# A change to a kernel

A Trainium2 kernel in Tile. Each change is traced through the code before it is run; then its result is given, and at the end why.

## The inputs

From the reference program:

~~~python
D_MODEL = 1024
BATCH = 1
SEQ = 256
DEPTH = 2
D_SSM = D_MODEL // 2
SSM_GROUP = 16
SSM_GROUPS = D_SSM // SSM_GROUP
SSM_STATE = 64
DT_MIN = 1e-3
DT_MAX = 1e-1
D_ATTN = D_MODEL - D_SSM
HEAD_DIM = 64
N_HEADS = D_ATTN // HEAD_DIM
MOBA_BLOCK = 256
MOBA_TOPK = 3
Q_CHUNK = 32
REL_BUCKETS = 32
REL_MAX_DIST = 128
CONV_WIDTH = 31
D_CONV = D_MODEL
FFN_HIDDEN = 2816
FFN_CONV_WIDTH = 3
N_EVEN = (DEPTH + 1) // 2
N_ODD = DEPTH // 2
EPS = 1e-6
_first_inputs = first_inputs
_narrow_inputs = first_inputs
GRID_W = 64
CTX_LEN = 256
N_MIXERS = 2
N_MLA = (DEPTH + 1) // 2
N_HYENA = DEPTH // 2
MLA_HEADS = 16
QK_NOPE = 64
QK_ROPE = 32
QK_DIM = QK_NOPE + QK_ROPE
V_HEAD = 64
Q_LORA = 512
KV_LORA = 256
ROPE_THETA = 10000.0
Q_BLOCK = 128
HY_BANDS = 16
HY_POS_DIM = 1 + 2 * HY_BANDS
HY_FILTER_HIDDEN = 64
HY_DECAY_SLOW = math.log(100.0) / 1.5
HY_DECAY_FAST = math.log(100.0) / 0.3
HY_FILTER_INIT = 0.02
D_FF = 2816
F32 = jnp.float32
_drawn_inputs = setup_inputs
def setup_inputs(seed=0):
    out = dict(first_inputs(seed))
    for name, value in second_inputs(seed + 1).items():
        if name != "x":
            out[name + "_2"] = value
    return out
def setup_inputs(seed=0):
    import zlib
    import numpy as np
    out = dict(_drawn_inputs(seed))
    spreads = {}
    factors = {'ctx_2': 8.0,
     'c_ctx_2': 8.0,
     'mod_b_2': 8.0,
     'norm_mix_g_2': 8.0,
     'norm_ffn_g_2': 22.964,
     'mla_w_dq_2': 8.0,
     'mla_g_q_2': 8.0,
     'mla_w_uq_2': 8.0,
     'mla_w_dkv_2': 6.514,
     'mla_g_kv_2': 8.0,
     'mla_w_uk_2': 8.0,
     'mla_w_uv_2': 6.418,
     'mla_w_o_2': 6.906,
     'hy_b_in_2': 8.0,
     'hy_conv_b_2': 8.0,
     'hy_f_b1_2': 4.041,
     'hy_f_freq1_2': 8.0,
     'hy_f_b2_2': 3.249,
     'hy_f_freq2_2': 8.0,
     'hy_decay_2': 4.539,
     'hy_b_out_2': 64.0,
     'ffn_conv_b_2': 61.019}
    for name, (base, spread) in spreads.items():
        noise = np.random.default_rng([zlib.crc32(name.encode()), seed]).standard_normal(out[name].shape)
        drawn = base * np.exp(spread * noise) if base else spread * noise
        out[name] = jnp.asarray(drawn.astype(out[name].dtype))
    for name, factor in factors.items():
        out[name] = (out[name] * factor).astype(out[name].dtype)
    return out
~~~

## The kernel

This version passes the check below. Parts that the changes do not touch are left out, as marked.

~~~python
import itertools
import math
from contextlib import ExitStack, contextmanager, nullcontext
from functools import partial
import numpy as np
import concourse.bass as bass
import concourse.tile as tile
from concourse import mybir
F32 = mybir.dt.float32
F32R = mybir.dt.float32r
I32 = mybir.dt.int32
AF = mybir.ActivationFunctionType
# ... lines 13 to 15 left out
P = 128
# ... lines 17 to 22 left out
TWO_PI = 2.0 * math.pi
# ... lines 24 to 38 left out
def constants():
# ... lines 40 to 46 left out
    ang = 2 * np.pi * (((2 * f[:, None] + 1) * t[None, :]) % 1024) / 1024
    c["hy_fre"], c["hy_fim"] = kt(np.cos(ang)), kt(np.sin(ang))
    ang = 2 * np.pi * (((2 * f[:, None] + 1) * (2 * t[None, :128] + 1)) % 2048) / 2048
# ... lines 50 to 54 left out
    ang = 2 * np.pi * (((2 * f[:, None] + 1) * (2 * t[None, :] + 1)) % 1024) / 1024
    cosm, sinm = np.cos(ang), np.sin(ang)
    f, n = np.arange(32), np.arange(32)
    ang = 2 * np.pi * (((2 * f[:, None] + 1) * (2 * n[None, :] + 1)) % 256) / 256
# ... lines 59 to 65 left out
    for n in (256, 64):
        ang = 2 * np.pi * (((2 * np.arange(n // 2)[:, None] + 1) * tau[None, :]) % (2 * n)) / (2 * n)
# ... lines 68 to 72 left out
    wpos = (2.0 * math.pi * np.arange(T, dtype=f32) / T).astype(f32)
# ... lines 74 to 86 left out
    cs, sn = np.cos(an).astype(np.float64).T, np.sin(an).astype(np.float64).T
# ... lines 88 to 121 left out
def pack(inp):
# ... lines 123 to 140 left out
    for nm in ("ssm_a_re", "ssm_a_im"):
        add(nm, i[nm][0].reshape(16, 2, 64).transpose(1, 2, 0).reshape(P, 16))
    ld = np.broadcast_to(i["ssm_log_dt"][0].reshape(16, 2, 1), (16, 2, 64))
    add("ssm_log_dt", ld.transpose(1, 2, 0).reshape(P, 16))
    for nm in ("ssm_b_re", "ssm_b_im"):
        add(nm, i[nm][0].reshape(16, 2, 64, 16).transpose(1, 2, 0, 3).reshape(P, 256))
    for nm in ("ssm_c_re", "ssm_c_im"):
        add(nm, i[nm][0].reshape(16, 2, 16, 64).transpose(1, 3, 0, 2).reshape(P, 256))
# ... lines 149 to 160 left out
    for nm in ("cm_b_in", "cm_dw_b", "cm_ln_g", "cm_ln_b", "cm_b_out"):
        add(nm, col(i[nm][0]))
# ... lines 163 to 181 left out
    for j, nm in enumerate(("hy_f_b1_2", "hy_f_freq1_2", "hy_f_b2_2", "hy_f_freq2_2")):
        h64[:64, j] = h64[64:, j] = i[nm][0]
# ... lines 184 to 236 left out
class Front:
    late, blocks = 5, 12
    def __init__(self, net, x, layer, gain, sh):
        self.net, self.x, self.layer, self.gain, self.sh = net, x, layer, gain, sh
        self.n, self.rest, self.held, self.r = 0, [], [], None
    def chunk(self, k):
# ... lines 243 to 246 left out
        if k == self.late:
# ... lines 248 to 251 left out
            s2 = self.sh[:, :, None].to_broadcast([P, DC, 2])
            net.split(self.zh[:, :, T:], self.zl[:, :, T:], s2)
        for k in ks:
            x, zh, zl = self.x[:, k, :], self.zh[:, k, :T], self.zl[:, k, :T]
            nc.scalar.activation(zh, x, AF.Copy, scale=self.g[:, k : k + 1])
            nc.vector.scalar_tensor_tensor(zl, x, self.g[:, k : k + 1], zh.bitcast(F32), op0=ALU.mult, op1=ALU.subtract)
# ... lines 258 to 269 left out
    def block(self, ps, wh, wl, evac):
# ... lines 271 to 274 left out
        if self.n == 0 or self.n == self.spread:
            with net.tc.issue_after(net.last.ins):
                r = next(self.stats)
# ... lines 278 to 285 left out
        for ps, evac in self.held:
# ... lines 287 to 292 left out
        self.held = []
        ks, self.rest = self.rest[:1], self.rest[1:]
        if ks:
            net.scaled(self.x, ks, self.r, self.g, self.sh, self.hi, self.lo)
class Net:
# ... lines 298 to 309 left out
        self.per = e(tc.tile_pool(name="per", bufs=1, reuse_waits="tile"))
        self.raw = e(tc.tile_pool(name="raw", bufs=5, reuse_waits="tile"))
        self.raws = [(self.raw, "raw")]
        self.mraw = e(tc.tile_pool(name="mraw", bufs=3, reuse_waits="tile"))
        self.hip = e(tc.tile_pool(name="hip", bufs=3, reuse_waits="tile"))
        self.lop = e(tc.tile_pool(name="lop", bufs=3, reuse_waits="tile"))
        self.tmp = e(tc.tile_pool(name="tmp", bufs=3, reuse_waits="tile"))
        self.ps = e(tc.tile_pool(name="ps", bufs=1, reuse_waits="tile", space=bass.MemoryType.PSUM))
        self.dram = e(tc.tile_pool(name="dram", bufs=1, reuse_waits="tile", space=bass.MemoryType.DRAM))
    def parall(self, name):
        t, w = next((t, w) for t, w in zip((self.p0, self.p1, self.p2), self.where) if name in w)
# ... lines 321 to 324 left out
    def banks(self, **rings):
        with self.tc.tile_pool(name="bk", bufs=1, reuse_waits="tile", space=bass.MemoryType.PSUM) as p:
            self.bk = p, rings
            yield
# ... lines 329 to 335 left out
        return self.ps.tile([P, 512], F32, name="sx", tag="sx", bufs=1)
    def t(self, shape, ring, bufs=None, dt=F32, pool=None):
        bufs = bufs or {"e": 4, "n": 5}.get(ring, 3)
# ... lines 339 to 342 left out
    def split(self, hi, lo, src):
        nc = self.nc
        nc.scalar.activation(hi, src, AF.Copy)
        return nc.vector.tensor_tensor(lo, src, hi.bitcast(F32), op=ALU.subtract)
# ... lines 347 to 349 left out
            return self.raw.tile([P, 1024], F32, name="raw")
# ... lines 351 to 353 left out
    def wsplit(self, src):
        nc = self.nc
        _, k, m = src.shape
        raw = self.room()
        nc.sync.dma_start(raw[:, : k * m].rearrange("p (k m) -> p k m", m=m), src)
        hi = self.hip.tile([P, 1024], F32R, name="hi")
# ... lines 360 to 406 left out
    def reduce_arg(self, out, x, shape, name, pool):
# ... lines 408 to 410 left out
        nc.vector.tensor_scalar(k, k, MAGIC, None, op0=ALU.subtract)
# ... lines 412 to 414 left out
        nc.vector.tensor_scalar(out, out, math.pi, -math.pi, op0=ALU.min, op1=ALU.max)
    def row(self, j):
        c = self.per.tile([P, D], F32, name="crow")
        self.nc.sync.dma_start(c, self.d["c_rows"][j : j + 1, :].to_broadcast([P, D]))
        self.nc.scalar.activation(c, c, AF.Silu)
        return c
    def dotted_with(self, layer, a, b, row, out):
        nc = self.nc
        for u in range(a, b):
            w = self.mraw.tile([P, D], F32, name="mraw")
# ... lines 425 to 429 left out
            yield
    def vectors(self, names):
        cs = self.per.tile([P, DC, 43], F32, name="cs")
        self.nc.vector.memset(cs, 0.0)
        for j, nm in enumerate(names):
            self.nc.scalar.activation(cs[:, :, 11 + 12 * j], self.parall(nm), AF.Silu)
        return cs
    def modulation(self, layer, blocks, cs, outs):
# ... lines 438 to 443 left out
        def product(g, wt, src, last=False):
            nc.tensor.matmul(acc[g * 32 : g * 32 + 32, :], wt, src, start=(g not in begun), stop=last)
            begun.add(g)
        n = 0
        for b in blocks:
            for k0 in range(0, 8, 2):
# ... lines 450 to 457 left out
                if k0 % 4 and n < 8 * len(blocks):
                    yield
# ... lines 460 to 466 left out
        for j, out in enumerate(outs):
# ... lines 468 to 472 left out
        yield
# ... lines 474 to 479 left out
    def dot(self):
        if next(self.dots[0][1], self) is self:
# ... lines 482 to 484 left out
    def step(self):
        if next(self.pending[0][1], self) is self:
# ... lines 487 to 500 left out
    def fill(self, n, after=None):
# ... lines 502 to 509 left out
    def behind(self, steps):
        with self.tc.issue_after(self.last.ins):
            return next(steps, steps) is not steps
# ... lines 513 to 517 left out
    def sums(self, st, c0, sq):
        for t in range(2):
            for i, q in enumerate(sq):
# ... lines 521 to 523 left out
    def rsqrt(self, v, n=2):
        nc = self.nc
        y, u = (self.t([P, n], nm + (str(n) if n > 2 else "")) for nm in ("ny", "nu"))
# ... lines 527 to 533 left out
    def spread(self, r, y):
        for t in range(2):
            self.nc.tensor.matmul(r[:, t * P : (t + 1) * P], y[:, t : t + 1].to_broadcast([P, P]), self.ident,
                                  start=True, stop=True)
    def stats(self, sq, dim):
# ... lines 539 to 543 left out
        yield last
        r = self.sx()
        self.spread(r, y)
        yield r[:, :T]
    def rstd(self, sq, dim, before=0, behind=0):
        steps = self.stats(sq, dim)
        self.fill(before, self.last)
        self.fill(behind, next(steps))
        return next(steps)
    def stats2(self, sq, sq2, r1):
# ... lines 554 to 563 left out
        yield None
# ... lines 565 to 568 left out
        yield r[:, :T]
    def sumsq(self, sq, src, k, n, scale=1.0, pool=None):
# ... lines 571 to 573 left out
        nc.scalar.activation(s, src, AF.Square, scale=scale)
# ... lines 575 to 580 left out
    def scaled(self, x, n, r, g, sh, hi, lo):
        nc = self.nc
        for k in range(n) if isinstance(n, int) else n:
            t = self.t([P, T], "n")
            nc.vector.scalar_tensor_tensor(t, x[:, k, :], g[:, k : k + 1], r, op0=ALU.mult, op1=ALU.mult)
            if sh is None:
                last = self.split(hi[:, k, :], lo[:, k, :], t)
            else:
                nc.scalar.activation(hi[:, k, :], t, AF.Identity, bias=sh[:, k : k + 1])
                last = nc.vector.scalar_tensor_tensor(lo[:, k, :], t, sh[:, k : k + 1], hi[:, k, :].bitcast(F32),
                                                      op0=ALU.add, op1=ALU.subtract)
        return last
    def operand(self):
        return (self.per.tile([P, DC, T], F32R, name="hh"), self.per.tile([P, DC, T], F32R, name="hl"))
    def norm(self, x, sq, g, sh, fill, r=None):
        if r is None:
            r = self.rstd(sq, D, *fill)
        hi, lo = self.operand()
        self.scaled(x, DC, r, g, sh, hi, lo)
# ... lines 600 to 618 left out
    def taps(self, z, w, j, b, src, offs):
        nc = self.nc
        nc.scalar.activation(z, src, AF.Identity, bias=b[:, j : j + 1], scale=w[0][:, j : j + 1])
        for k, o in enumerate(offs[1:], 1):
            a, s = (slice(-o, T), slice(0, T + o)) if o < 0 else (slice(0, T - o), slice(o, T))
            nc.vector.scalar_tensor_tensor(z[:, a], src[:, s], w[k][:, j : j + 1], z[:, a], op0=ALU.mult, op1=ALU.add)
    @contextmanager
    def more(self, bufs):
        with self.tc.tile_pool(name="raw2", bufs=bufs, reuse_waits="tile") as p:
            self.raws.append((p, "raw2"))
            self.hold = 5
            yield
            self.raws.pop()
    def down(self, w, hi, lo, evac, every=1.0, then=None, acc=None):
# ... lines 633 to 638 left out
        self.linear(w, range(Front.late, DC), hi, lo, evac, acc=acc)
    def ffn1(self, l, x, hi, lo, g2, sq, sq2=None, pool=None, mid=None, front=None, at={}, then=None):
        nc, d = self.nc, self.d
        with self.tc.tile_pool(name=f"ffn{l}", bufs=1, reuse_waits="tile") as fp:
# ... lines 643 to 663 left out
    def ffn2(self, l, x, hi, lo, g2, sq, mid, front=None):
        nc, d = self.nc, self.d
        with self.tc.tile_pool(name=f"ffn{l + 2}", bufs=1, reuse_waits="tile") as fp:
# ... lines 667 to 686 left out
    def softmax_t(self, s, nk, pth, ptl, qt, pool):
# ... lines 688 to 690 left out
        p = s if pool is None else self.t([P, nk], f"sp{nk}", 2, pool=pool)
# ... lines 692 to 697 left out
        for k in range(nk // P):
            nc.tensor.transpose(tr[:, k * P : (k + 1) * P], p[:, k * P : (k + 1) * P], self.ident)
        v = tr[:, :nk].rearrange("p (k q) -> p k q", q=P)
        self.split(pth[:, : nk // P, qt * P : (qt + 1) * P], ptl[:, : nk // P, qt * P : (qt + 1) * P], v)
    def ssm_params(self, sp, spt):
        nc, d, dram = self.nc, self.d, self.dram
        G = 16
        v = nc.vector
        S = [P, G]
        def small(name):
            return spt.tile(S, F32, name=name)
        are, aim = self.parall("ssm_a_re"), self.parall("ssm_a_im")
# ... lines 710 to 712 left out
        v.tensor_tensor(lr, are, dt, op=ALU.mult)
# ... lines 714 to 716 left out
        sn, cs, ab = small("s_sn"), small("s_cs"), small("s_ab")
        nc.scalar.activation(sn, th, AF.Sin)
        v.scalar_tensor_tensor(ab, th, -1.0, th, op0=ALU.mult, op1=ALU.max)
        v.tensor_scalar(ab, ab, -1.0, math.pi / 2, op0=ALU.mult, op1=ALU.add)
        nc.scalar.activation(cs, ab, AF.Sin)
        pr = sp.tile([P, 14, G], F32, name="pr")
        pi = sp.tile([P, 14, G], F32, name="pi")
        v.memset(pr[:, 0, :], 1.0)
        v.memset(pi[:, 0, :], 0.0)
        v.tensor_tensor(pr[:, 1, :], mag, cs, op=ALU.mult)
        v.tensor_tensor(pi[:, 1, :], mag, sn, op=ALU.mult)
        def cmul(o, n, a, b):
            t1 = self.t([P, 4, G], "s_t1", 1, pool=spt)[:, :n, :]
            br_, bi_ = (q[:, b : b + 1, :].to_broadcast([P, n, G]) for q in (pr, pi))
            ar_, ai_ = pr[:, a : a + n, :], pi[:, a : a + n, :]
            v.tensor_tensor(pr[:, o : o + n, :], ar_, br_, op=ALU.mult)
            v.tensor_tensor(t1, ai_, bi_, op=ALU.mult)
            v.tensor_tensor(pr[:, o : o + n, :], pr[:, o : o + n, :], t1, op=ALU.subtract)
            v.tensor_tensor(pi[:, o : o + n, :], ar_, bi_, op=ALU.mult)
            v.tensor_tensor(t1, ai_, br_, op=ALU.mult)
            v.tensor_tensor(pi[:, o : o + n, :], pi[:, o : o + n, :], t1, op=ALU.add)
# ... lines 738 to 745 left out
        v.tensor_scalar(nr, pr[:, 1, :], 1.0, None, op0=ALU.subtract)
        v.tensor_tensor(den, are, are, op=ALU.mult)
# ... lines 748 to 750 left out
        v.tensor_tensor(cr, nr, are, op=ALU.mult)
        v.tensor_tensor(t, pi[:, 1, :], aim, op=ALU.mult)
        v.tensor_tensor(cr, cr, t, op=ALU.add)
        v.tensor_tensor(cr, cr, den, op=ALU.mult)
        v.tensor_tensor(ci, pi[:, 1, :], are, op=ALU.mult)
        v.tensor_tensor(t, nr, aim, op=ALU.mult)
        v.tensor_tensor(ci, ci, t, op=ALU.subtract)
# ... lines 758 to 760 left out
        bbr = spt.tile([P, G, 32], F32, name="bbr")
        bbi = spt.tile([P, G, 32], F32, name="bbi")
        nc.gpsimd.memset(bbr, 0.0)
        nc.gpsimd.memset(bbi, 0.0)
        bc = lambda a: a[:, :, None].to_broadcast([P, G, 16])
        t2 = self.t([P, G, 16], "s_t2", 1, pool=spt)
        v.tensor_tensor(bbr[:, :, :16], bc(cr), bre, op=ALU.mult)
        v.tensor_tensor(t2, bc(ci), bim, op=ALU.mult)
        v.tensor_tensor(bbr[:, :, :16], bbr[:, :, :16], t2, op=ALU.subtract)
        v.tensor_tensor(bbi[:, :, :16], bc(cr), bim, op=ALU.mult)
        v.tensor_tensor(t2, bc(ci), bre, op=ALU.mult)
        v.tensor_tensor(bbi[:, :, :16], bbi[:, :, :16], t2, op=ALU.add)
        prr = spt.tile([P, 8, G], F32, name="prr")
        pir = spt.tile([P, 8, G], F32, name="pir")
        for k in range(8):
            nc.scalar.activation(prr[:, k, :], pr[:, 7 - k, :], AF.Copy)
            nc.scalar.activation(pir[:, k, :], pi[:, 7 - k, :], AF.Copy)
        qr = sp.tile([P, G, 9, 16], F32, name="qr")
        qi = sp.tile([P, G, 9, 16], F32, name="qi")
        def outer(o1, o2, n, pr, pi, yr, yi, sign, g0):
            gs = slice(g0, g0 + 4)
            sh = [P, 4, n, 16]
            pw = lambda q: q[:, 0:n, gs].rearrange("p n g -> p g n")[:, :, :, None].to_broadcast(sh)
            vv = lambda q: q[:, gs, None, :16].to_broadcast(sh)
            x = self.t([P, 4, 9, 16], "stt", 1, pool=spt)[:, :, :n, :]
            v.tensor_tensor(o1, pw(pr), vv(yr), op=ALU.mult)
            v.tensor_tensor(x, pw(pi), vv(yi), op=ALU.mult)
            v.tensor_tensor(o1, o1, x, op=ALU.subtract)
            v.tensor_tensor(o2, pw(pr), vv(yi), op=ALU.mult)
            v.tensor_tensor(x, pw(pi), vv(yr), op=ALU.mult)
            if sign > 0:
                v.tensor_tensor(o2, o2, x, op=ALU.add)
            else:
                v.scalar_tensor_tensor(o2, o2, -1.0, x, op0=ALU.mult, op1=ALU.subtract)
        tt_ = sp.tile([P, G, 2, 2, 64], F32, name="tt_")
        for g0 in range(0, G, 4):
            yield
            t1 = [self.t([P, 4, 8, 16], f"st1{n}", 2, pool=spt) for n in range(2)]
            outer(t1[0], t1[1], 8, prr, pir, bbr, bbi, 1, g0)
            for n in range(2):
                tr = self.ring("s")
                for g in range(4):
                    nc.tensor.transpose(tr[:, g * P : (g + 1) * P], t1[n][:, g].rearrange("p r h -> p (r h)"), self.ident)
                nc.scalar.activation(tt_[:, g0 : g0 + 4, :, n, :], tr.rearrange("p (g a m) -> p g a m", g=4, a=2), AF.Copy)
        for g0 in range(0, G, 4):
            yield
            outer(qr[:, g0 : g0 + 4], qi[:, g0 : g0 + 4], 9, pr, pi, cre, cim, -1, g0)
        yield
        kt = spt.tile([P, 8, P], F32, name="ktab")
        for par in range(2):
            ps = self.ring("s")
            r = slice(par * 64, par * 64 + 64)
            for s in range(4):
                for q in range(4):
                    gp = 4 * s + q
                    o = ps[q * 32 : q * 32 + 32, s * P : (s + 1) * P]
                    for n, (bb, qq) in enumerate(((bbr, qr), (bbi, qi))):
                        nc.tensor.matmul(o, bb[r, gp, :], qq[r, gp, 0:8, :].rearrange("p r h -> p (r h)"),
                                         start=(n == 0), stop=(n == 1), tile_position=(par * 64, q * 32))
            nc.scalar.activation(kt[:, 4 * par : 4 * par + 4, :].rearrange("p s m -> p (s m)"), ps, AF.Copy)
        dk = spt.tile([P, 8, 16], F32, name="dk")
        i16 = spt.tile([P, 16], F32, name="i16")
        nc.sync.dma_start(i16, d["k_i16"])
        v.tensor_tensor(dk, i16[:, None, :].to_broadcast([P, 8, 16]),
                        self.parall("ssm_dk")[:, :, None].to_broadcast([P, 8, 16]), op=ALU.mult)
        v.tensor_tensor(kt[:, :, 0:16], kt[:, :, 0:16], dk, op=ALU.add)
        kd = dram.tile([8, 4, 16, P], F32, name="kd")
        for q in range(4):
            nc.gpsimd.dma_start(kd[:, q, :, :].rearrange("s h m -> h s m"), kt[q * 32 : q * 32 + 16, :, :])
        kmat = sp.tile([P, 32, P], F32, name="kmat")
        nc.gpsimd.memset(kmat, 0.0)
        for j in range(8):
            nc.gpsimd.dma_start(kmat[j * 16 : j * 16 + 16, :, j * 16 :],
                              kd.rearrange("s q h m -> h (s q) m")[:, :, : (8 - j) * 16])
        self.ssm_t = dict(pr=pr, pi=pi, qr=qr, qi=qi, tt=tt_, kmat=kmat)
        yield
    def ssm_blocks(self, sp, ut):
        nc, v = self.nc, self.nc.vector
        us = sp.tile([P, 8, 8, 16], F32, name="us")
        for j0 in range(0, 8, 4):
            ps = self.ax()
            for j in range(4):
                for q in range(4):
                    nc.tensor.matmul(ps[q * 32 : q * 32 + 32, j * P : (j + 1) * P], ut[:, q, j0 + j :: 8], self.ident,
                                     start=True, stop=True)
            nc.scalar.activation(us[:, :, j0 : j0 + 4, :].rearrange("p s j h -> p j s h"),
                                 ps.rearrange("p (j s h) -> p j s h", j=4, s=8), AF.Copy)
        u2 = sp.tile([P, 8, 4, 32], F32, name="u2")
        for s0 in range(0, 8, 4):
            ps = self.ax()
            for s in range(4):
# ... lines 852 to 858 stand in the diff
        G = 16
        ug = lambda g: u2[:, g % 8, g // 8, :]
        wt = sp.tile([P, 2, 4, P], F32, name="wt", tag="ut")
        for par in range(2):
            ps = self.sx()
            for s in range(4):
                for q in range(4):
                    gp = 4 * s + q
                    nc.tensor.matmul(ps[q * 32 : q * 32 + 32, s * P : (s + 1) * P], ug(2 * gp + par),
                                     t["tt"][:, gp, par].rearrange("p n m -> p (n m)"), start=True, stop=True)
            nc.scalar.activation(wt[:, par].rearrange("p s m -> p (s m)"), ps, AF.Copy)
        X = sp.tile([P, 2, G, 33], F32, name="X")
        v.memset(X[:, :, :, 0:1], 0.0)
        for n in range(2):
            ps = self.sx()
            for par in range(2):
                for s in range(4):
                    nc.tensor.matmul(ps[par * 64 : par * 64 + 64, s * P : (s + 1) * P],
                                     wt[:, par, s, n * 64 : n * 64 + 64], self.ident, start=True, stop=True)
            nc.scalar.activation(X[:, n, :, 1:], ps.rearrange("p (g b) -> p g b", b=32), AF.Copy)
        tx = sp.tile([P, 2, 2, G, 8, 3], F32, name="tx", tag="tt_")
        X4 = X[:, :, :, 1:].rearrange("p n g (m i) -> p n g m i", i=4)
        def step(dst, src, k0, nk):
# ... lines 882 to 894 stand in the diff
            s = 1 << k
# ... lines 896 to 901 stand in the diff
        t, X = self.ssm_t, self.ssm_x
        ug = lambda g: u2[:, g % 8, g // 8, :]
        ys = sp.tile([P, 8, 8, 16], F32, name="ys", tag="us")
        for par in range(2):
            ps = self.sx()
            r = slice(par * 64, par * 64 + 64)
            for s in range(4):
                for n in range(3):
                    for q in range(4):
                        gp = 4 * q + s
                        o = ps[q * 32 : q * 32 + 32, s * P : (s + 1) * P]
                        if n == 0:
                            nc.tensor.matmul(o, ug(2 * gp + par), t["kmat"][:, 16 * par + gp, :], start=True, stop=False)
                        else:
                            w = t["qr"] if n == 1 else t["qi"]
                            nc.tensor.matmul(o, X[r, n - 1, gp, 0:32], w[r, gp, 1:9, :].rearrange("p r h -> p (r h)"),
                                             start=False, stop=(n == 2), tile_position=(par * 64, q * 32))
            nc.scalar.activation(ys[:, :, par::2, :], ps.rearrange("p (s i h) -> p i s h", s=4, i=8), AF.Copy)
        y = sp.tile([P, 4, T], F32, name="y", tag="ut")
        yi = y.rearrange("p q (b i) -> p i q b", i=8)
        for i0 in range(0, 8, 4):
            tr = self.sx()
            for i in range(4):
                nc.tensor.transpose(tr[:, i * P : (i + 1) * P], ys[:, i0 + i].rearrange("p s h -> p (s h)"), self.ident)
            nc.scalar.activation(yi[:, i0 : i0 + 4], tr.rearrange("p (i q b) -> p i q b", i=4, q=4), AF.Copy)
        yc = sp.tile([P, 4, T], F32, name="yc", tag="u2")
        yhl = sp.tile([P, 2, 4, T], F32R, name="yhl", tag="kmat")
        yh, yl = yhl[:, 0], yhl[:, 1]
        for c in range(0, 4, 2):
            cc = slice(c, c + 2)
            q = yc[:, cc]
            nc.scalar.activation(q, y[:, cc], AF.Square)
            v.tensor_scalar(q, q, 0.044715, 1.0, op0=ALU.mult, op1=ALU.add)
            v.tensor_tensor(q, q, y[:, cc], op=ALU.mult)
            nc.scalar.activation(q, q, AF.Tanh, scale=math.sqrt(2.0 / math.pi))
            v.scalar_tensor_tensor(q, q, 1.0, y[:, cc], op0=ALU.add, op1=ALU.mult)
            self.split(yh[:, cc], yl[:, cc], q)
        return yc, yh, yl
    def layer_ab(self, x, hi, lo, g1, sq, sp, u2, vals, front):
        nc, d = self.nc, self.d
        v = nc.vector
        with self.tc.tile_pool(name="ab", bufs=1, reuse_waits="tile") as ap, self.banks(mm=2, s=2, ax=1, o=1):
            big = sp.tile([P, 12 * T], F32R, name="at", tag="tt_")
            at = big[:, : 8 * T].rearrange("p (i c t) -> p i c t", i=2, c=4)
            side = [big[:, o * T : o * T + T] for o in range(8, 12)]
            gb = ap.tile([P, 4], F32, name="gb")
            v.tensor_scalar(gb, self.parall("glu_b"), 0.5, None, op0=ALU.mult)
            def qk(c):
                o = [[side[2 * m + i] if c % 2 else self.t([P, T], f"qk{m}{i}", 1, F32R, ap) for i in range(2)] for m in range(2)]
                turned = lambda a: a.rearrange("p (t q) -> p t q", q=P)[:, :, ::-1]
                def evac(m, acc):
                    if m < 8:
                        self.split(*(turned(a) for a in o[0]), acc.rearrange("p (t q) -> p t q", q=P))
                    else:
# ... lines 956 to 965 stand in the diff
                    with self.tc.issue_after(self.last.ins):
                        yc, yh, yl = self.ssm_out(sp, ap, u2)
            ch, cl = self.operand()
            def evac_glu(m, acc):
                th = self.t([P, T], "e")
                nc.scalar.activation(th, acc, AF.Tanh, scale=0.25, bias=gb[:, m : m + 1])
                y = self.t([P, T], "e")
                v.scalar_tensor_tensor(y, th, 1.0, yc[:, m, :], op0=ALU.add, op1=ALU.mult)
                nc.scalar.activation(ch[:, m, :], y, AF.Copy, scale=0.25)
                v.scalar_tensor_tensor(cl[:, m, :], y, 0.25, ch[:, m, :].bitcast(F32), op0=ALU.mult, op1=ALU.subtract)
            self.linear(d["glu_w"], range(4), yh, yl, evac_glu)
            self.need(0)
            part = lambda a, i: lambda k: a[:, k, :] if k < 4 else at[:, i, k - 4, :]
            self.down(d["ab_out"], part(ch, 0), part(cl, 1), self.residual(x, g1, sq, front=front))
    def moba_heads(self, c, qk, vals, at, ap):
        nc = self.nc
        v = nc.vector
        tiles = ((0, P), (P, T))
        bias = [self.bias_rows(2 * c + e, ap) for e in range(2)]
        s = [self.ring("s") for _ in range(2)]
        for qt, (c0, nk) in enumerate(tiles):
            for i, (a, b) in enumerate(((0, 0), (1, 0), (0, 1))):
                for e in range(2):
                    r = slice(e * 64, e * 64 + 64)
                    nc.tensor.matmul(s[e][:, c0 : c0 + nk], qk[0][a][r, qt * P : qt * P + P], qk[1][b][r, :nk],
                                     start=(i == 0), stop=(i == 2))
        pt = []
        for e in range(2):
            sb = self.t([P, 384], "ssb", 3, pool=ap)
            m, sm, ri = (self.t([P, 2], n, 4) for n in ("smax2", "ssum2", "sinv2"))
            for qt, (c0, nk) in enumerate(tiles):
                v.scalar_tensor_tensor(sb[:, c0 : c0 + nk], s[e][:, c0 : c0 + nk], 0.125, bias[e][:, T - nk :],
                                       op0=ALU.mult, op1=ALU.add)
                v.tensor_reduce(m[:, qt : qt + 1], sb[:, c0 : c0 + nk], axis=AX.X, op=ALU.max, negate=True)
                nc.scalar.activation(sb[:, c0 : c0 + nk], sb[:, c0 : c0 + nk], AF.Exp, bias=m[:, qt : qt + 1],
                                     accum_out=sm[:, qt : qt + 1])
            v.reciprocal(ri, sm)
            for qt, (c0, nk) in enumerate(tiles):
                v.tensor_scalar(sb[:, c0 : c0 + nk], sb[:, c0 : c0 + nk], ri[:, qt : qt + 1], None, op0=ALU.mult)
            tr = self.ax()
            for k in range(3):
                nc.tensor.transpose(tr[:, k * P : (k + 1) * P], sb[:, k * P : (k + 1) * P], self.ident)
            p = self.t([P, 384], "pt", 2, pool=ap)
            nc.scalar.activation(p.rearrange("p (k q) -> p k q", q=P)[:, :, ::-1],
                                 tr[:, :384].rearrange("p (k q) -> p k q", q=P), AF.Copy)
            pt.append(p)
        o = self.ring("o")[:, :T]
        for kt, qs, ps in ((0, slice(0, T), slice(0, T)), (1, slice(P, T), slice(T, 384))):
            for e in range(2):
                nc.tensor.matmul(o[e * 64 : e * 64 + 64, qs], vals[:, kt, c * P + e * 64 : c * P + e * 64 + 64], pt[e][:, ps],
                                 start=(kt == 0), stop=(kt == 1))
        self.split(at[:, 0, c, :], at[:, 1, c, :], o)
    def bias_table(self, bp):
        nc, d = self.nc, self.d
        oh = bp.tile([33, 384], F32, name="oh")
        rb = bp.tile([33, 8], F32, name="rb")
        nc.sync.dma_start(oh, d["k_bucket"])
        nc.sync.dma_start(rb, d["relb"])
        ps = self.sx()
        nc.tensor.matmul(ps[:8, :384], rb, oh, start=True, stop=True)
        ln = bp.tile([8, 384], F32, name="ln")
        nc.scalar.activation(ln, ps[:8, :384], AF.Copy)
        self.bd = self.dram.tile([8, 384], F32, name="bd")
        nc.scalar.dma_start(self.bd, ln)
    def bias_rows(self, h, pool):
        t = self.t([P, T], "bias", 3, pool=pool)
        src = self.bd[h]
        ap = bass.AP(tensor=src.tensor, offset=src.offset, ap=[[1, P], [1, T]])
        self.nc.scalar.dma_start(t, ap)
        return t
    def turn_pairs(self, out, j, a, pool):
        nc, v = self.nc, self.nc.vector
        eo = self.t([P, T], "eo", 2, pool=pool)
        v.tensor_tensor(eo[:, :P], a[:, :P], a[:, : P - 1 : -1], op=ALU.add)
        v.tensor_tensor(eo[:, P:], a[:, :P], a[:, : P - 1 : -1], op=ALU.subtract)
        tr = self.ax()
        for t in range(2):
            nc.tensor.transpose(tr[:, t * P : (t + 1) * P], eo[:, t * P : (t + 1) * P], self.ident)
        nc.scalar.activation(out[:, :, j * P : (j + 1) * P], tr[:, :T].rearrange("p (t c) -> p t c", c=P), AF.Copy)
    def cm_filter(self, cp):
# ... lines 1046 to 1056 left out
        yield
# ... lines 1058 to 1064 left out
        yield cf, cg, H
    def layer_cm(self, x, hi, lo, g1, sq, cmf, front):
        nc, d = self.nc, self.d
        v = nc.vector
        with self.tc.tile_pool(name="cm", bufs=1, reuse_waits="tile") as cp:
            cf, cg, H = cmf
            db, db2, bm = (cp.tile([P, n], F32, name=nm) for nm, n in (("cmdb", 8), ("cmdb2", 8), ("cmbm", 1)))
# ... lines 1072 to 1074 left out
            v.tensor_scalar(db, self.parall("cm_dw_b"), bm, None, op0=ALU.subtract)
# ... lines 1076 to 1079 left out
            at = [cp.tile([P, 2, b - a], F32, name=f"cmat{n}") for n, (a, b) in enumerate(cols)]
            au = [cp.tile([P, b - a], F32, name=f"cmau{n}") for n, (a, b) in enumerate(cols)]
            for a in au:
                nc.gpsimd.memset(a, 0.0)
            def pair(j):
# ... lines 1085 to 1087 left out
                def val(m, acc):
# ... lines 1089 to 1095 left out
                    v.tensor_tensor(au[n][:32, cc], at[n][:32, 0, cc], at[n][:32, 1, cc], op=ALU.subtract)
# ... lines 1097 to 1104 left out
            def part(n, a, b):
                s = slice(a, b)
                vr, vi = (self.mm()[:, : b - a] for _ in range(2))
                for i, q in enumerate((vr, vi)):
                    nc.tensor.matmul(q, cf[:, i, :], at[n][:, 1 - i, :], start=True, stop=True)
                for i, p, q, sign in ((0, vr, vi, -1.0), (1, vi, vr, 1.0)):
                    t1 = self.t([P, 512], "dt", 3, pool=cp)[:, : b - a]
                    v.tensor_tensor(Y[:, i, s], H[:, 0, s], p, op=ALU.mult)
                    v.tensor_tensor(t1, H[:, 1, s], q, op=ALU.mult)
                    v.scalar_tensor_tensor(Y[:, i, s], t1, sign, Y[:, i, s], op0=ALU.mult, op1=ALU.add,
                                           accum_out=su[:, i, n : n + 1])
                yield
# ... lines 1117 to 1120 left out
                yield
            parts = [part(n, a, b) for n, (a, b) in enumerate(cols)]
# ... lines 1123 to 1139 left out
            for j in range(8):
# ... lines 1141 to 1149 left out
                v.scalar_tensor_tensor(z[:, j, : P - 1 : -1], ps[:, P:T], db2[:, j : j + 1], od, op0=ALU.add, op1=ALU.subtract)
# ... lines 1151 to 1160 left out
    def kv_latent(self, hi, lo, ckh, ckl, pe, half, kv, pool=None, acc=None):
# ... lines 1162 to 1171 left out
        yield
        stats = self.stats(sq, 256)
        next(stats)
        yield
        self.scaled(kv, 2, next(stats), self.parall("g_kv"), None, ckh[:, :, s], ckl[:, :, s])
        yield
    def ctx_operand(self, cxp, ch, cl, modc):
# ... lines 1179 to 1181 left out
        sh = modc[:, 0:8]
# ... lines 1183 to 1187 left out
        yield
# ... lines 1189 to 1193 left out
        yield
        with self.tc.issue_after(self.last.ins):
            r = next(stats)
        for k in range(DC):
            t = self.t([P, T], "n2", pool=cxp)
            nc.vector.scalar_tensor_tensor(t, cx[k], g[:, k : k + 1], r, op0=ALU.mult, op1=ALU.mult)
            nc.scalar.activation(ch[:, k, :], t, AF.Identity, bias=sh[:, k : k + 1])
            nc.vector.scalar_tensor_tensor(cl[:, k, :], t, sh[:, k : k + 1], ch[:, k, :].bitcast(F32),
                                           op0=ALU.add, op1=ALU.subtract)
        yield
    def layer_mla(self, x, hi, lo, g1, sq, ckh, ckl, pe, final, front):
        nc, d = self.nc, self.d
        v = nc.vector
        with self.tc.tile_pool(name="mla", bufs=1, reuse_waits="tile") as mp:
            turn = itertools.cycle(("mm", "s"))
            both = lambda: self.ring(next(turn))
# ... lines 1210 to 1216 left out
            next(latent)
# ... lines 1218 to 1241 left out
            with self.tc.issue_after(self.last.ins):
                r = next(qst)
# ... lines 1244 to 1265 left out
            def scores(j, qq):
                out = []
                for i in range(2):
                    k = (2 * j + i) % 4
                    for qt in range(2):
# ... lines 1271 to 1275 left out
                        p = self.t([P, 512], "sp", 4, pool=mp)
# ... lines 1277 to 1326 left out
    def hy_filters(self, fp, hp, H):
# ... lines 1328 to 1350 left out
        nc.sync.dma_start(dec, d["hy_decay"].to_broadcast([P, D]))
        v.scalar_tensor_tensor(dec, dec, -1.0, dec, op0=ALU.mult, op1=ALU.max)
        fre, fim = (hp.tile([P, 2, T], F32, name=nm) for nm in ("fre", "fim"))
        nc.sync.dma_start(fre, d["k_hy_fre"])
        nc.sync.dma_start(fim, d["k_hy_fim"])
        yield
        cur, w = z, w1
        for n in range(2):
# ... lines 1359 to 1366 left out
            yield
        net = b
        for t in range(2):
            win = fp.tile([P, D], F32, name="win")
            nc.scalar.activation(win, dec, AF.Exp, scale=tt[:, t : t + 1])
            for n in range(2):
                s = slice(n * 512, n * 512 + 512)
                pf, pb = self.ax(), self.ax()
                for i, q in enumerate((pf, pb)):
# ... lines 1376 to 1382 left out
                v.tensor_tensor(hd[:, t, s], f, b, op=ALU.subtract)
                if t == 0:
                    v.tensor_tensor(hs[:1, 0, s], hs[:1, 0, s], skip[:, s], op=ALU.add)
                yield
        for n in range(2):
            s = slice(n * 512, n * 512 + 512)
            for i, (m, m0, src) in enumerate(((fre, 0, hs), (fre, P, hs), (fim, 0, hd), (fim, P, hd))):
                ps = self.ax()
                for k in range(2):
                    nc.tensor.matmul(ps, m[:, k, m0 : m0 + P], src[:, k, s], start=(k == 0), stop=(k == 1))
                nc.scalar.activation(H[:, i, s], ps, AF.Copy)
                yield
    def layer_hy(self, x, hi, lo, g1, sq, hyp, H, front):
        nc, d = self.nc, self.d
        v = nc.vector
        with self.tc.tile_pool(name="hy", bufs=1, reuse_waits="tile") as hp:
# ... lines 1399 to 1408 left out
            def conv(dst, j, acc):
                z = self.t([P, T], "e")
                nc.scalar.activation(z, acc, AF.Identity, bias=self.par("hy_b_in", j))
                self.taps(dst, w, j, cb, z, (0, -1, 1))
# ... lines 1413 to 1428 left out
            hx = hyf.enter_context(self.tc.tile_pool(name="hx", bufs=1, reuse_waits="tile"))
            x1 = hx.tile([P, 8, T], F32, name="x1")
            Y = hyp.tile([P, 4, D], F32, name="Y", tag="hsd")
            def part(n, f):
# ... lines 1433 to 1437 left out
                for q, a, b, op in ((f, pa, pb, ALU.add), (2 + f, pb, pa, ALU.subtract)):
                    t1 = self.t([P, 512], "dt", 3, pool=hx)
                    v.tensor_tensor(Y[:, q, s], hr, a, op=ALU.mult)
                    v.tensor_tensor(t1, hi_, b, op=ALU.mult)
                    v.tensor_tensor(Y[:, q, s], Y[:, q, s], t1, op=op)
# ... lines 1443 to 1448 left out
            for j in range(8):
# ... lines 1450 to 1458 left out
                v.tensor_tensor(y[:, : P - 1 : -1], pa, od, op=ALU.subtract)
# ... lines 1460 to 1464 left out
    def run(self, out):
        nc, d, per = self.nc, self.d, self.per
# ... lines 1467 to 1472 left out
        cs = self.vectors(("c",))
# ... lines 1474 to 1479 left out
        with self.tc.tile_pool(name="sp", bufs=1, reuse_waits="tile") as sp:
            ut = sp.tile([P, 4, T], F32, name="ut")
            with self.tc.tile_pool(name="spt", bufs=1, reuse_waits="tile") as spt, self.banks(mm=4, ax=1, s=1):
# ... lines 1483 to 1491 left out
                params = self.ssm_params(sp, spt)
                next(params)
                with self.tc.issue_after(self.chain.ins):
                    next(params)
                hi, lo = self.operand()
                g = per.tile([P, DC], F32, name="a00")
                with self.tc.manual_schedule(engines={nc.sync.engine}):
                    for half in range(2):
# ... lines 1500 to 1513 left out
                        with self.tc.issue_after(last.ins):
                            for _ in range((2, 1)[half]):
                                next(params)
                for m in range(4):
                    nc.scalar.activation(ut[:, m, :], acc[m][:, :T], AF.Copy)
                u2 = self.ssm_blocks(sp, ut)
                self.bias_table(spt)
                vals = sp.tile([P, 2, 512], F32, name="vals")
# ... lines 1522 to 1539 left out
            self.layer_ab(x, hi, lo, six(0, 2), sq, sp, u2, vals, f)
# ... lines 1541 to 1553 left out
        def mid():
            self.need(2)
            with self.tc.issue_after(self.last.ins):
                cmf.extend(next(cm))
        self.ffn1(0, x, f, None, six(0, 5), sq, mid=mid, front=f2, at={8: lambda: next(cm)})
# ... lines 1559 to 1573 left out
        with self.tc.tile_pool(name="lat", bufs=1, reuse_waits="tile") as lat:
# ... lines 1575 to 1582 left out
            with self.tc.tile_pool(name="cx", bufs=1, reuse_waits="tile") as cxp:
# ... lines 1584 to 1586 left out
                def context():
# ... lines 1588 to 1591 left out
                    next(latent)
# ... lines 1593 to 1598 left out
                with self.more(4):
                    self.ffn1(1, x, f, None, six(1, 5), sq, sq2, lat, context, f2, {j: lambda: next(ctx) for j in (15, 17, 18)}, latent)
# ... lines 1601 to 1623 left out
        with self.tc.tile_pool(name="hyH", bufs=1, reuse_waits="tile") as hyp:
# ... lines 1625 to 1642 left out
        for k in range(0, DC, 2):
            c = o[:, k : k + 2, :]
            v.tensor_tensor(c, c, r[:, None, :].to_broadcast([P, 2, T]), op=ALU.mult)
# ... lines 1646 to 1661 left out
~~~

## The check

Each version is built for the chip and then run in the instruction-level simulator with its race detector on. The run must end, and the outputs must be finite and agree with the reference within bounds. A version can fail by a data race, a semaphore race, a deadlock, NaN or inf, wrong values, a read of memory that it has not written, or a refusal by the build. The simulator fills memory that was never written with NaN and refuses most reads of bytes that still belong to an earlier tile. Tile gives a tile its slot at its first write; tiles of one tag take their slots in the order in which the code first writes them, while other ready work may be reordered; a deadlock over slots is found when the kernel is built. The race detector takes semaphore waits and drains, with what follows from them, as order. Queue order serves between TensorE's matmuls and transposes, except in the row-tile case below; on another engine it does not order a compute instruction's write after an earlier compute instruction's read, whatever the distance. It also counts as data races, when nothing orders them, two engines on one PSUM bank and 32-partition quadrant, reads included; two matmuls from different row tiles of one tiling mode into one bank and quadrant; and two Pool instructions in which different Q7 cores both read or both write the same 16 partitions, the cores being counted from each operand's start partition. A wait on an engine's compute instruction covers its earlier compute instructions. Most reads of SBUF or PSUM bytes last written under another tensor's name are refused, padding included.

## Change 1, to the kernel above

~~~diff
--- before.py
+++ after.py
@@ -852,7 +852,7 @@
                 nc.tensor.transpose(ps[:, s * P : (s + 1) * P], us[:, s0 + s].rearrange("p j h -> p (j h)"), self.ident)
             nc.scalar.activation(u2[:, s0 : s0 + 4].rearrange("p s q b -> p (s q b)"), ps, AF.Copy)
         return u2
-    def ssm(self, sp, u2):
+    def ssm(self, sp, ap, u2):
         nc, d, dram = self.nc, self.d, self.dram
         v = nc.vector
         t = self.ssm_t
@@ -882,13 +882,14 @@
             _, _, _, nm, _ = dst.shape
             sh = [P, G, nm, nk]
             pw = lambda q: q[:, k0 : k0 + nk, :].rearrange("p k g -> p g k")[:, :, None, :]
-            t1, t2 = tx[:, 0, :, :, :nm, :nk], tx[:, 1, :, :, :nm, :nk]
-            for n in range(2):
-                v.tensor_tensor(t1[:, n], src[:, n].to_broadcast(sh), pw(t["pr"]).to_broadcast(sh), op=ALU.mult)
-                v.tensor_tensor(t2[:, n], src[:, 1 - n].to_broadcast(sh), pw(t["pi"]).to_broadcast(sh), op=ALU.mult)
-            for n in range(2):
-                v.tensor_tensor(dst[:, n], dst[:, n], t1[:, n], op=ALU.add)
-                v.tensor_tensor(dst[:, n], dst[:, n], t2[:, n], op=ALU.subtract if n == 0 else ALU.add)
+            for n, e in enumerate((v, nc.gpsimd)):
+                t1, t2 = (tx[:, n, i, :, :nm, :nk] for i in range(2))
+                e.tensor_tensor(t1, src[:, n].to_broadcast(sh), pw(t["pr"]).to_broadcast(sh), op=ALU.mult)
+                e.tensor_tensor(t2, src[:, 1 - n].to_broadcast(sh), pw(t["pi"]).to_broadcast(sh), op=ALU.mult)
+                e.tensor_tensor(t1, t1, t2, op=ALU.subtract if n == 0 else ALU.add)
+            for n, e in enumerate((v, nc.gpsimd)):
+                e.tensor_tensor(dst[:, n], dst[:, n], tx[:, n, 0, :, :nm, :nk], op=ALU.add)
+        yield
         for i in range(1, 4):
             step(X4[:, :, :, :, i : i + 1], X4[:, :, :, :, i - 1 : i], 8, 1)
         for k in range(3):
@@ -896,6 +897,7 @@
             step(X4[:, :, :, s:, 3:4], X4[:, :, :, : 8 - s, 3:4], 11 + k, 1)
         step(X4[:, :, :, 1:, 0:3], X4[:, :, :, :7, 3:4], 8, 3)
         self.ssm_x = X
+        yield
     def ssm_out(self, sp, ap, u2):
         nc, dram = self.nc, self.dram
         v = nc.vector
@@ -956,10 +958,13 @@
                         self.split(*o[1], acc)
                 self.linear(d["ab_in"], [4 + c, 8 + c], hi, lo, evac)
                 return o
-            self.ssm(sp, u2)
+            states = self.ssm(sp, ap, u2)
+            next(states)
             cur = qk(0)
             for c in range(4):
                 nxt = qk(c + 1) if c < 3 else None
+                if c == 0:
+                    next(states)
                 self.moba_heads(c, cur, vals, at, ap)
                 cur = nxt
                 if c == 1:
~~~

### Trace

1. The diff, hunk by hunk.
   - Signature: `ssm(self, sp, ap, u2)` gains `ap`. No printed line of its body uses it.
   - `step`: the products and sums are split by n. VectorE takes n=0 and GpSimd takes n=1, over `tx` (tag `tt_`, [P,2,2,16,8,3]), `X` and `pr`/`pi`, all in SBUF.
   - A `yield` is added after the `step` definition, before the first call of `step`.
   - A final `yield` follows `self.ssm_x = X`.
   - `layer_ab`: the generator is created and advanced once before `qk(0)`. It is advanced a second time at c=0, after `nxt = qk(1)` and before `moba_heads(0)`.

2. Arithmetic of the new `step`. For n=0, t1 = re·pr, t2 = im·pi, and t1 − t2 is added to dst re. For n=1, t1 = im·pr, t2 = re·pi, and t1 + t2 is added to dst im. That is the complex product, as before up to rounding. Indices: `tx[:, n, i, :, :nm, :nk]` is [P,16,nm,nk]. The calls have (nm,nk) = (8,1) three times, then (7,1), (6,1), (4,1), and last (7,3). All fit in 8 by 3. The generator expression for t1, t2 is unpacked at once, so its n is the current one.

3. Does an in-place pass go wrong? For k=1, s=2, dst is blocks 2..7 and src is blocks 0..5 of column 3, so they overlap. Both engines' products are traced before either `dst` add. VectorE's add to `dst[:, 0]` overwrites what GpSimd reads as `src[:, 1 - n]` with n=1. That is a write after a read across engines, in tracked tiles, and the semaphore comes from Tile's access history. The values are right.

4. Is GpSimd allowed these operands? `X`, `tx`, `pr` and `pi` are `sp` tiles in SBUF, and no PSUM is touched. The Trainium skill's GPSIMD page gives elementwise `tensor_tensor` to that engine, slower than VectorE. The patterns have the partition dim and three free dims, as the former VectorE ones had. Every operand starts at partition 0, so core k always handles partitions 16k..16k+15 and no two cores meet on one group. VectorE's two SBUF inputs start in the same quadrant too. This closes.

5. Generator protocol. `next(states)` number one runs the `wt` matmuls, the `X` memset and copies, the `tx = sp.tile(...)` call and the definition of `step`, and stops at the new `yield`. Number two, at c=0, runs all seven steps, sets `self.ssm_x` and stops at the last `yield`, so no StopIteration arises. `ssm_out` reads `self.ssm_x` later: its call sits after `if c == 1:`, behind both advances. The Python side closes.

6. Where is `tx` first written now? The call `sp.tile([P, 2, 2, G, 8, 3], F32, name="tx", tag="tt_")` takes no slot. The slot comes at the first write, which is `e.tensor_tensor(t1, ...)` in the first `step`, now inside the second `next(states)`. Which other tiles bear tag `tt_` in `sp`, a pool with bufs=1? They are `tt_` itself from `ssm_params`, `tx`, and `big = sp.tile([P, 12 * T], F32R, name="at", tag="tt_")`.

7. Order of first writes before the change: `tt_` in `ssm_params`; then `tx`, as the whole of `ssm` was traced before `qk(0)`; then `big`. `tx` had its last read in the last `step`, so its slot was free for `big` with no dependence on anything later.

8. Order after the change, by hand.
   - First advance: `tt_` is read by the `wt` matmuls, its last use. `tx` is unwritten.
   - `qk(0)`: c % 2 is 0, so the four destinations come from `self.t(..., 1, F32R, ap)`. `big` is untouched.
   - Loop c=0: `nxt = qk(1)`. c % 2 is 1, so the destinations are `side[2 * m + i]`, that is `big[:, o*T : o*T+T]` for o = 8..11. `evac` does `self.split(...)` into them. This is the first write of `big`, which takes the single `tt_` slot once `tt_` is released.
   - Then `next(states)`: the first product writes `tx`, which asks for the same slot. `big` holds it.

9. Can `big` be released before `tx` needs it? A release waits for all of a tile's accessors. Those of `big` include `moba_heads(1)` and `moba_heads(3)` through `side`. They include `self.split(at[:, 0, c, :], at[:, 1, c, :], o)` for c = 0..3. The last are the reads in `self.down(d["ab_out"], part(ch, 0), part(cl, 1), ...)`, where k ≥ 4 selects `at[:, i, k - 4, :]`. All are traced after the first write of `tx`.

10. Do those last reads depend on `tx`? `down` contracts over eight k tiles: k<4 from `ch`/`cl`, k≥4 from `at`. `ch` and `cl` are written by `evac_glu` from `yc` and from the `glu_w` product of `yh`, `yl`. These come from `ssm_out`, whose matmuls read `X[r, n - 1, gp, 0:32]`. The steps update `X` through `tx`. The chain is: `tx` write → slot of `big` released → `down` finished reading `at` → `ch` → `yh` → `X` → `tx` adds → `tx` write. It is a cycle.

11. Could a reordering of ready work escape it, by letting every `at` matmul of `down` run before the `ch` ones? The body of `down` is partly left out. The printed ending is `self.linear(w, range(Front.late, DC), hi, lo, evac, acc=acc)`, over output blocks of which each needs both halves before its `evac`. The accumulators of `down` come from the `mm=2` banks, fewer than the eight output blocks, so some block's `at` reads wait for an earlier block's evacuation and hence for `ch`. The cycle holds. Nor can `tx` overtake `big`: tiles of one tag get their first write in code order, and `big` is first.

12. Other tags, briefly. `wt` has tag `ut` and is written and read in the first part; `y` takes that tag later. `ys` takes `us`, `yc` takes `u2` and `yhl` takes `kmat`, all in `ssm_out`, still in code order after the steps. `X` has its own tag and survives the split. No second cycle appears.

13. Weighing. The new GpSimd arithmetic is legal and gives the right values. The fault is the placement of the first `yield`: it moves the first write of `tx` behind the first write of `big` in the one-slot tag `tt_`, while the release of `big` needs results computed through `tx`. This is fixed by code order and does not hang on timing. The slot allocation should find it at build as a deadlock, before any simulation.

Verdict before the run: it deadlocks (chance of passing: 3 in 100).

### Result

The version deadlocked.

~~~text
DeadlockException: Deadlock detected!
Tile cs_5982 (needed by I-5983, InstMemset from kernel.py::433) is waiting for a slot of tag 'cs' (without tag= or offset=, a tile's tag is its name) of pool 'per' (bufs=1); all of that tag's slots are held by cs_85.
Tile crow_7940 (needed by I-7941, InstDMACopy from kernel.py::418) is waiting for a slot of tag 'crow' (without tag= or offset=, a tile's tag is its name) of pool 'per' (bufs=1); all of that tag's slots are held by crow_879.
Tile tx_955 (needed by I-1121, InstTensorTensor from kernel.py::887) is waiting for a slot of tag 'tt_' of pool 'sp' (bufs=1); all of that tag's slots are held by at_893.
Tile sx_1446 (needed by I-1447, InstMatmult from kernel.py::916) is waiting for a slot of tag 'sx' (without tag= or offset=, a tile's tag is its name) of pool 'ps' (bufs=1); all of that tag's slots are held by sx_1396.
Tile mraw_1929 (needed by I-1930, InstDMACopy from kernel.py::425) is waiting for a slot of tag 'mraw' (without tag= or offset=, a tile's tag is its name) of pool 'mraw' (bufs=3); all of that tag's slots are held by mraw_1783, mraw_1853, mraw_1890.
Tile raw_1934 (needed by I-1935, InstDMACopy from kernel.py::358) is waiting for a slot of tag 'raw' (without tag= or offset=, a tile's tag is its name) of pool 'raw' (bufs=5); all of that tag's slots are held by raw_1786, raw_1790, raw_1829, raw_1857, raw_1894.
Tile hi_1831 (needed by I-1833, InstActivation from kernel.py::345) is waiting for a slot of tag 'hi' (without tag= or offset=, a tile's tag is its name) of pool 'hip' (bufs=3); all of that tag's slots are held by hi_1736, hi_1761, hi_1806.
If the tiles on a line above must be live at the same time, raise bufs= for their tag or give some of them another tag.
  line 1661, in kernel: with tile.TileContext(nc, schedule_with_timeline_sim=True) as tc:
~~~

## Trying a fix

Steps 6 to 10 of the trace found this fault: `tx_955`, needed by I-1121 at kernel.py::887, waits for tag `tt_` of `sp` (bufs=1), held by `at_893`, the tile `big`. The repair must take `tx` off that tag; the halves fit `us` and `ut`, idle between `ssm_blocks` or `wt` and `ssm_out`.

~~~diff
--- before.py
+++ after.py
@@ -877,5 +877,5 @@
                                      wt[:, par, s, n * 64 : n * 64 + 64], self.ident, start=True, stop=True)
             nc.scalar.activation(X[:, n, :, 1:], ps.rearrange("p (g b) -> p g b", b=32), AF.Copy)
-        tx = sp.tile([P, 2, 2, G, 8, 3], F32, name="tx", tag="tt_")
+        tx = [sp.tile([P, 2, G, 8, 3], F32, name=f"tx{n}", tag=g) for n, g in enumerate(("us", "ut"))]
         X4 = X[:, :, :, 1:].rearrange("p n g (m i) -> p n g m i", i=4)
         def step(dst, src, k0, nk):
@@ -884,10 +884,10 @@
             pw = lambda q: q[:, k0 : k0 + nk, :].rearrange("p k g -> p g k")[:, :, None, :]
             for n, e in enumerate((v, nc.gpsimd)):
-                t1, t2 = (tx[:, n, i, :, :nm, :nk] for i in range(2))
+                t1, t2 = (tx[n][:, i, :, :nm, :nk] for i in range(2))
                 e.tensor_tensor(t1, src[:, n].to_broadcast(sh), pw(t["pr"]).to_broadcast(sh), op=ALU.mult)
                 e.tensor_tensor(t2, src[:, 1 - n].to_broadcast(sh), pw(t["pi"]).to_broadcast(sh), op=ALU.mult)
                 e.tensor_tensor(t1, t1, t2, op=ALU.subtract if n == 0 else ALU.add)
             for n, e in enumerate((v, nc.gpsimd)):
-                e.tensor_tensor(dst[:, n], dst[:, n], tx[:, n, 0, :, :nm, :nk], op=ALU.add)
+                e.tensor_tensor(dst[:, n], dst[:, n], tx[n][:, 0, :, :nm, :nk], op=ALU.add)
         yield
         for i in range(1, 4):
~~~

Each half needs 768 floats per partition, and both tags already hold 1024, so no space is added. First writes run `us`, `tx0`, `ys` and `ut`, `wt`, `tx1`, `y`; every release precedes its successor's inputs, so neither order closes a cycle. `big` now waits only for `tt_`. What remains is a second fault hidden by the deadlock, in the GpSimd operations or in a left-out line that uses either tag. That risk looks small. Chance of passing: 88 in 100.

The patched version passed the check.

The run confirms that `tx0` in `us` and `tx1` in `ut` end the deadlock, and that the GpSimd half passes; the patched version was not run on a chip. The patch cures the fault. It keeps both yields and the engine split and gives up no overlap that the printed lines show. A tag of its own would also do if `sp` has 6 KiB per partition to spare, which no run tested. Nor must the repair take `tx` off the tag, as the try says: a tag of its own for `big`, a second slot for `tt_`, or the second `next(states)` placed before `qk(1)` would also break this cycle, given the space where a slot is added. No run tested these either.

## Why change 1 failed

The rule that decides is the check's own: a tile takes its slot at its first write, and tiles of one tag are first written in code order. Before the change, `self.ssm(sp, u2)` was traced whole before `qk(0)`, so the last read of `tx` stood ahead of the first write of `big`, and nothing that `tx` needed lay behind `big`.

On a chip. The build stops while the instructions are being ordered, so no program exists and nothing reaches a chip.

The trace in hindsight. Steps 6 to 10 decided it, and they hold. The recount agrees with step 2 on the shapes, (8,1) three times, (7,1), (6,1), (4,1) and (7,3), and with step 11 on the banks: `mm=2` against eight output blocks. Step 11 rested partly on the left-out body of `down`; the build's stop shows that the scheduler found no order that escaped. Step 12's view that the other tags make no second cycle is supported by the patched version, which keeps both yields and the VectorE/GpSimd split and changes only where `tx` lives.

To carry over. When a generator's `yield`, or any other move, delays work past other code, list the tiles whose first write it delays. Check, for each of their tags, whether other tiles of that tag now hold all its slots first and need the delayed result before any of them is released. With one slot, one such tile is enough.
